# Query duplication for attention moved from the vector engine to GpSimd, with attention jobs, top-k rounds and GpSimd remainders re-placed

A Trainium2 kernel in raw Bass, reviewed for correctness before it was run.

## The reference

~~~python
import jax, jax.numpy as jnp
from jax import lax
import numpy as np
D_MODEL = 1024
BATCH = 1
SEQ = 512
DEPTH = 1
CHUNK = 64
Q_BLOCK = 64
ROPE_THETA = 500000.0
EPS = 1e-6
A_HEADS = 8
A_HEAD_DIM = 64
A_WIDTH = A_HEADS * A_HEAD_DIM
IDX_HEADS = 16
IDX_DIM = 64
TOPK_MAX = 256
B_HEADS = 4
B_HEAD_DIM = 128
B_WIDTH = B_HEADS * B_HEAD_DIM
CONV_WIDTH = 4
IN_SIZES = (
    A_WIDTH, A_WIDTH, A_WIDTH, A_WIDTH,
    IDX_HEADS * IDX_DIM, IDX_DIM, IDX_HEADS,
    B_WIDTH, B_WIDTH, B_WIDTH, B_WIDTH, B_WIDTH,
    B_HEADS, B_HEADS,
    D_MODEL, D_MODEL,
)
N_IN = sum(IN_SIZES)
kernel_name = 'hybrid_dsa_mlstm_gated_merge'
def rmsnorm(x, g):
    x32 = x.astype(jnp.float32)
    y = x32 * lax.rsqrt(jnp.mean(x32 * x32, axis=-1, keepdims=True) + EPS)
    return (y * g.astype(jnp.float32)).astype(x.dtype)
def head_norm(x, g):
    shp = x.shape
    x32 = x.astype(jnp.float32).reshape(shp[:-1] + (B_HEADS, B_HEAD_DIM))
    mu = jnp.mean(x32, axis=-1, keepdims=True)
    var = jnp.mean(jnp.square(x32 - mu), axis=-1, keepdims=True)
    y = ((x32 - mu) * lax.rsqrt(var + EPS)).reshape(shp)
    return (y * g.astype(jnp.float32)).astype(x.dtype)
def partial_rope(x, pos):
    d = x.shape[-1]
    rd = d // 4
    half = rd // 2
    inv = ROPE_THETA ** (-(jnp.arange(half, dtype=jnp.float32) * 2.0 / rd))
    ang = pos.astype(jnp.float32)[:, None] * inv[None, :]
    cos = jnp.cos(ang)[:, None, :]
    sin = jnp.sin(ang)[:, None, :]
    x32 = x.astype(jnp.float32)
    x1, x2, rest = x32[..., :half], x32[..., half:rd], x32[..., rd:]
    out = jnp.concatenate([x1 * cos - x2 * sin, x1 * sin + x2 * cos, rest], axis=-1)
    return out.astype(x.dtype)
def causal_conv(u, w, b):
    K = w.shape[0]
    S = u.shape[1]
    up = jnp.pad(u, ((0, 0), (K - 1, 0), (0, 0)))
    return sum(up[:, j:j + S] * w[j] for j in range(K)) + b
def dsa_attention(q, k, v, qi, ki, wi, k_sel):
    Bsz, S, H, Dh = q.shape
    nblk = S // Q_BLOCK
    kchunk = jnp.arange(S) // CHUNK
    ki32 = ki.astype(jnp.float32)
    def blocks(a):
        return jnp.moveaxis(a.reshape((Bsz, nblk, Q_BLOCK) + a.shape[2:]), 1, 0)
    qpos = jnp.arange(S).reshape(nblk, Q_BLOCK)
    def one_block(args):
        q_b, qi_b, wi_b, pos_b = args
        s_idx = jnp.einsum('bthd,bsd->bths', qi_b.astype(jnp.float32), ki32) * (IDX_DIM ** -0.5)
        score = jnp.einsum('bth,bths->bts', wi_b.astype(jnp.float32), jax.nn.relu(s_idx))
        qchunk = pos_b // CHUNK
        admissible = kchunk[None, :] <= qchunk[:, None]
        score = jnp.where(admissible[None], score, -jnp.inf)
        _, idx = lax.top_k(score, k_sel)
        valid = (idx // CHUNK) <= qchunk[None, :, None]
        k_g = jax.vmap(lambda kb, ib: kb[ib])(k, idx)
        v_g = jax.vmap(lambda vb, ib: vb[ib])(v, idx)
        logits = jnp.einsum('bthd,btjhd->bthj', q_b.astype(jnp.float32),
                            k_g.astype(jnp.float32)) * (Dh ** -0.5)
        logits = jnp.where(valid[:, :, None, :], logits, -jnp.inf)
        p = jax.nn.softmax(logits, axis=-1)
        out = jnp.einsum('bthj,btjhd->bthd', p, v_g.astype(jnp.float32))
        return out.astype(q.dtype)
    out = lax.map(one_block, (blocks(q), blocks(qi), blocks(wi), qpos))
    return jnp.moveaxis(out, 0, 1).reshape(Bsz, S, H * Dh)
def mlstm_chunkwise(q, k, v, log_i, log_f):
    Bsz, H, S, dk = q.shape
    dv = v.shape[-1]
    nc = S // CHUNK
    def to_chunks(a):
        a = a.astype(jnp.float32)
        return jnp.moveaxis(a.reshape((Bsz, H, nc, CHUNK) + a.shape[3:]), 2, 0)
    xs = (to_chunks(q), to_chunks(k), to_chunks(v), to_chunks(log_i), to_chunks(log_f))
    causal = jnp.tril(jnp.ones((CHUNK, CHUNK), dtype=bool))
    def step(carry, xc):
        C, n, m = carry
        qc, kc, vc, li, lf = xc
        b = jnp.cumsum(lf, axis=-1)
        D = jnp.where(causal, b[..., :, None] - b[..., None, :] + li[..., None, :], -jnp.inf)
        m_inter = b + m[..., None]
        m_t = jnp.maximum(m_inter, jnp.max(D, axis=-1))
        w_inter = jnp.exp(m_inter - m_t)
        P = jnp.exp(D - m_t[..., None])
        s_qk = jnp.einsum('bhtd,bhsd->bhts', qc, kc) * P
        num = (w_inter[..., None] * jnp.einsum('bhtd,bhde->bhte', qc, C)
               + jnp.einsum('bhts,bhse->bhte', s_qk, vc))
        den = w_inter * jnp.einsum('bhtd,bhd->bht', qc, n) + jnp.sum(s_qk, axis=-1)
        h = num / jnp.maximum(jnp.abs(den), jnp.exp(-m_t))[..., None]
        b_L = b[..., -1]
        g = b_L[..., None] - b + li
        m_new = jnp.maximum(b_L + m, jnp.max(g, axis=-1))
        decay = jnp.exp(b_L + m - m_new)
        wk = jnp.exp(g - m_new[..., None])
        C_new = decay[..., None, None] * C + jnp.einsum('bhs,bhsd,bhse->bhde', wk, kc, vc)
        n_new = decay[..., None] * n + jnp.einsum('bhs,bhsd->bhd', wk, kc)
        return (C_new, n_new, m_new), h
    init = (jnp.zeros((Bsz, H, dk, dv), jnp.float32),
            jnp.zeros((Bsz, H, dk), jnp.float32),
            jnp.zeros((Bsz, H), jnp.float32))
    _, hs = lax.scan(step, init, xs)
    return jnp.moveaxis(hs, 0, 2).reshape(Bsz, H, S, dv)
def setup_inputs(seed: int = 0) -> dict:
    key = jax.random.key(seed)
    ks = jax.random.split(key, 12)
    f32 = jnp.float32
    x = jax.random.normal(ks[0], (BATCH, SEQ, D_MODEL), f32)
    norm_g = 1.0 + 0.05 * jax.random.normal(ks[1], (DEPTH, D_MODEL), f32)
    w_in = jax.random.normal(ks[2], (DEPTH, D_MODEL, N_IN), f32) * D_MODEL ** -0.5
    conv_w = jax.random.normal(ks[3], (DEPTH, CONV_WIDTH, 2 * B_WIDTH), f32) * CONV_WIDTH ** -0.5
    conv_b = 0.02 * jax.random.normal(ks[4], (DEPTH, 2 * B_WIDTH), f32)
    b_igate = 0.1 * jax.random.normal(ks[5], (DEPTH, B_HEADS), f32)
    b_fgate = 3.0 + 3.0 * jax.random.uniform(ks[6], (DEPTH, B_HEADS), f32)
    head_norm_g = 1.0 + 0.05 * jax.random.normal(ks[7], (DEPTH, B_WIDTH), f32)
    w_branch_a = jax.random.normal(ks[8], (DEPTH, A_WIDTH, D_MODEL), f32) * A_WIDTH ** -0.5
    w_branch_b = jax.random.normal(ks[9], (DEPTH, B_WIDTH, D_MODEL), f32) * B_WIDTH ** -0.5
    w_out = jax.random.normal(ks[10], (DEPTH, D_MODEL, D_MODEL), f32) * D_MODEL ** -0.5
    final_norm_g = 1.0 + 0.05 * jax.random.normal(ks[11], (D_MODEL,), f32)
    return {'x': x, 'norm_g': norm_g, 'w_in': w_in, 'conv_w': conv_w, 'conv_b': conv_b,
            'b_igate': b_igate, 'b_fgate': b_fgate, 'head_norm_g': head_norm_g,
            'w_branch_a': w_branch_a, 'w_branch_b': w_branch_b, 'w_out': w_out,
            'final_norm_g': final_norm_g}
def reference(x, norm_g, w_in, conv_w, conv_b, b_igate, b_fgate, head_norm_g,
              w_branch_a, w_branch_b, w_out, final_norm_g):
    Bsz, S, _ = x.shape
    pos = jnp.arange(S)
    k_sel = min(TOPK_MAX, S // 4)
    offsets = np.cumsum(IN_SIZES)[:-1]
    for l in range(DEPTH):
        h = rmsnorm(x, norm_g[l])
        (a_q, a_k, a_v, a_z, i_q, i_k, i_w,
         b_q, b_k, b_v, b_z, b_o, b_i, b_f, g_a, g_b) = jnp.split(h @ w_in[l], offsets, axis=-1)
        q_a = partial_rope(a_q.reshape(Bsz, S, A_HEADS, A_HEAD_DIM), pos)
        k_a = partial_rope(a_k.reshape(Bsz, S, A_HEADS, A_HEAD_DIM), pos)
        v_a = a_v.reshape(Bsz, S, A_HEADS, A_HEAD_DIM)
        q_i = partial_rope(i_q.reshape(Bsz, S, IDX_HEADS, IDX_DIM), pos)
        k_i = partial_rope(i_k[:, :, None, :], pos)[:, :, 0]
        w_i = i_w * IDX_HEADS ** -0.5
        o_a = dsa_attention(q_a, k_a, v_a, q_i, k_i, w_i, k_sel)
        y_a = (o_a * jax.nn.silu(a_z)) @ w_branch_a[l]
        qk_b = jax.nn.silu(causal_conv(jnp.concatenate([b_q, b_k], axis=-1), conv_w[l], conv_b[l]))
        q_b, k_b = jnp.split(qk_b, 2, axis=-1)
        def heads(t):
            return t.reshape(Bsz, S, B_HEADS, B_HEAD_DIM).transpose(0, 2, 1, 3)
        log_i = (b_i + b_igate[l]).astype(jnp.float32).transpose(0, 2, 1)
        log_f = jax.nn.log_sigmoid((b_f + b_fgate[l]).astype(jnp.float32)).transpose(0, 2, 1)
        cell = mlstm_chunkwise(heads(q_b), heads(k_b) * B_HEAD_DIM ** -0.5, heads(b_v), log_i, log_f)
        cell = cell.transpose(0, 2, 1, 3).reshape(Bsz, S, B_WIDTH).astype(x.dtype)
        h_b = head_norm(jax.nn.sigmoid(b_o) * cell, head_norm_g[l])
        y_b = (h_b * jax.nn.silu(b_z)) @ w_branch_b[l]
        merged = jax.nn.sigmoid(g_a) * y_a + jax.nn.sigmoid(g_b) * y_b
        x = x + merged @ w_out[l]
    return rmsnorm(x, final_norm_g)
_drawn_inputs = setup_inputs
def setup_inputs(seed=0):
    import zlib
    import numpy as np
    out = dict(_drawn_inputs(seed))
    spreads = {}
    factors = {'conv_b': 8.0, 'b_igate': 8.0, 'head_norm_g': 3.752}
    for name, (base, spread) in spreads.items():
        noise = np.random.default_rng([zlib.crc32(name.encode()), seed]).standard_normal(out[name].shape)
        drawn = base * np.exp(spread * noise) if base else spread * noise
        out[name] = __import__('jax').numpy.asarray(drawn.astype(out[name].dtype))
    for name, factor in factors.items():
        out[name] = (out[name] * factor).astype(out[name].dtype)
    return out
~~~

## The kernel before

This version passed the check below.

Parts that the change does not touch are left out, as marked.

~~~python
from contextlib import ExitStack
import concourse.bass as bass
from concourse import mybir
ALU = mybir.AluOpType
ACT = mybir.ActivationFunctionType
F32 = mybir.dt.float32
F32R = mybir.dt.float32r
P = 128
D_MODEL = 1024
SEQ = 512
CHUNK = 64
EPS = 1e-6
A_HEADS, A_DIM = 8, 64
IDX_HEADS, IDX_DIM = 16, 64
B_HEADS, B_DIM = 4, 128
CONV_WIDTH = 4
TOPK = min(256, SEQ // 4)
ROPE_THETA = 500000.0
ROT = A_DIM // 4
HALF = ROT // 2
WIDTH = 512
TILES = SEQ // P
KT = D_MODEL // P
KW = WIDTH // P
SIZES = (("aq", 512), ("ak", 512), ("av", 512), ("az", 512), ("iq", 1024), ("ik", 64), ("iw", 16),
         ("bq", 512), ("bk", 512), ("bv", 512), ("bz", 512), ("bo", 512), ("bi", 4), ("bf", 4),
         ("ga", 1024), ("gb", 1024))
COL = {}
N_IN = 0
# ... lines 30 to 32 left out
SMALL_A = IDX_DIM + IDX_HEADS
SMALL = SMALL_A + 2 * B_HEADS
GROUPS = ("iq0", "iq1", "aq", "ak", "bq", "bk", "bv", "av", "bo", "bz", "az")
GROUP_COL = {"iq0": COL["iq"], "iq1": COL["iq"] + WIDTH, **{n: COL[n] for n in GROUPS[2:]}}
CHAN_GROUPS = ("bq", "bk")
UNITS = [("small", 0)] + [(g, j) for g in GROUPS for j in ((3, 2, 1) if g in ("iq0", "iq1") else range(TILES))]
UNIT = {u: n for n, u in enumerate(UNITS)}
N_IQ = 6
STAGED = [u for u in UNITS if u[0] in ("iq0", "iq1", "aq", "ak")]
SLOT = 1024
N_SMALL_SLOTS = 1
GATE0 = N_SMALL_SLOTS + 4 * len(GROUPS)
OUT0 = GATE0 + 3 * KT
N_SLOTS = OUT0 + KT
DVE_SLOTS = (0, OUT0 + 2, OUT0 + 4, OUT0 + 6, OUT0 + 7)
RAW = 3
LAST_PLACE = OUT0 + KT - 2
LATE0 = OUT0 + KT - 3
SPLIT = 7
RELUS = 4
def group_slot(g):
    return N_SMALL_SLOTS + 4 * GROUPS.index(g)
SCORES = [(i, h) for i in (3, 2, 1) for h in range(IDX_HEADS)]
ATTN = [(i, h) for i in range(TILES) for h in range(A_HEADS)]
def first_quarter(g):
    return 4 * [u[0] for u in UNITS].index(g)
def score_place(s):
    return first_quarter("iq1") + 4 + (4 * s) // 5
def attn_place(s):
    return first_quarter("bo") + 6 + s
SPLIT_AT = {attn_place(A_HEADS * i - 6) if i else attn_place(-2): i for i in range(TILES)}
def plan():
    at = {}
    def put(p, *job):
        at.setdefault(p, []).append(job)
    first = {g: first_quarter(g) for g in GROUPS}
    put(first["iq0"], "small_tok")
    put(first["iq0"] + 3, "ik_chan")
    put(first["iq0"] + 8, "gate_rows", 1)
    put(first["iq0"] + 8, "gate_rows", 0)
    put(first["iq1"] + 3, "gate_cols")
    for n, u in enumerate(STAGED):
        put(4 * UNIT[u] + 4 + 2, "stage_chan", n)
    for s in range(len(SCORES)):
        put(score_place(s), "score", s)
    for h in range(B_HEADS):
        p = first["av"] + 4 * h
        put(p, "decay_rows", h)
        put(p, "qk_b", h, 0)
# ... lines 82 to 84 left out
        for i in range(TILES):
            put(p + 4 + i, "pv_b", h, i)
    for p in range(len(ATTN) + 4):
        q = attn_place(p)
        if p >= 4:
            put(q, "pv_a", p - 4)
        if 2 <= p < len(ATTN) + 2:
            put(q, "probs_chan", p - 2)
        if p < len(ATTN):
            put(q, "qk_a", p)
    for j in range(TILES):
# ... lines 96 to 99 left out
SIDE, FIRST = plan()
OUT_UNITS = [(i, s, slice(s * WIDTH, (s + 1) * WIDTH)) for i in range(TILES) for s in range(2)][:-1] + \
    [(TILES - 1, 1, slice(WIDTH, WIDTH + WIDTH // 2)), (TILES - 1, 2, slice(WIDTH + WIDTH // 2, 2 * WIDTH))]
LAST_SIDE = ("out_a_chan", TILES - 1)
RING_OF = {"small_tok": "tr", "ik_chan": "tr", "gate_rows": "tr", "gate_cols": "tr", "stage_chan": "tr",
           "decay_rows": "tr", "probs_chan": "tr", "out_a_chan": "tr", "out_b_chan": "tr",
           "score": "q", "qk_b": "q", "qk_a": "q", "pv_b": "o", "pv_a": "o"}
def fills():
# ... lines 108 to 110 left out
    for job in [job for p in sorted(SIDE) for job in SIDE[p]] + [LAST_SIDE]:
        order[job] = len(order)
        ring = RING_OF[job[0]]
        if job[0] == "pv_a" and ATTN[job[1]][1]:
            bank[job] = bank[("pv_a", job[1] - 1)]
            before[job] = None
        else:
            bank[job] = n[ring] % 2
            before[job] = last.get((ring, bank[job]))
            n[ring] += 1
        last[(ring, bank[job])] = job
    return bank, before, order
BANK, BEFORE, ORDER = fills()
OUT_ORDER = sorted([("out_a_chan", j) for j in range(TILES)] + [("out_b_chan", j) for j in range(TILES)],
                   key=ORDER.get)
ROUNDS = TOPK // 8
def round_plan():
    at = {}
    start = score_place(IDX_HEADS - 1) + 1
    for r in range(ROUNDS):
        at.setdefault(start + 2 * r, []).append((3, r))
    pairs = start + 2 * ROUNDS
    assert pairs > score_place(len(SCORES) - 1)
    for r in range(ROUNDS):
        at.setdefault(pairs + 3 * r, []).append((2, r))
        at.setdefault(pairs + 3 * r, []).append((1, r))
    return at
TOPK_AT = round_plan()
NO_KEY = -3.0e38
TAKEN = -3.3e38
BETWEEN = -3.15e38
MASKED = -1.0e30
def hybrid_kernel(nc, x, norm_g, w_in, conv_w, conv_b, b_igate, b_fgate, head_norm_g,
                  w_branch_a, w_branch_b, w_out, final_norm_g, ident_d, rope_d, out):
    ctx = ExitStack()
    with ctx:
        def sem(name):
            return ctx.enter_context(nc.semaphore(name))
        top = [(nc.sbuf_base + 31) // 32 * 32]
        def zone(size):
# ... lines 151 to 216 left out
        PACKED = P * TILES * (TILES + 1) // 2
# ... lines 218 to 242 left out
        U_LEN = SEQ + CONV_WIDTH
# ... lines 244 to 248 left out
        assert z_b == z_a + 18432
        w_late = [at(f"w_late{n}", [P, SLOT], F32, place)
                  for n, place in enumerate((z_a + 16384, z_a + 20480, z_h + 8192))]
        x_norm = at("x_norm", [P, TILES, D_MODEL], F32, z_f)
        iq_parts = at("iq_parts", [P, 2, IDX_HEADS // 2, 3 * P], F32R, z_f)
# ... lines 254 to 268 left out
        pj = [ctx.enter_context(nc.psum_tensor(f"pj{b}", [P, WIDTH], F32)) for b in range(2)]
        tr = [ctx.enter_context(nc.psum_tensor(f"tr{b}", [P, WIDTH], F32)) for b in range(2)]
        qb = [ctx.enter_context(nc.psum_tensor(f"qb{b}", [P, WIDTH], F32)) for b in range(2)]
        ob = [ctx.enter_context(nc.psum_tensor(f"ob{b}", [P, WIDTH], F32)) for b in range(2)]
        start_banks = [pj[0], pj[1], tr[0], tr[1], qb[0], qb[1], ob[0], ob[1]]
        BANKS = {"tr": tr, "q": qb, "o": ob}
# ... lines 275 to 293 left out
        side_done = sem("side_done")
        small_copied = sem("small_copied")
        ik_ready = sem("ik_ready")
        ik_hi_made = sem("ik_hi_made")
        ik_lo_made = sem("ik_lo_made")
        v_ones_made = sem("v_ones_made")
        rows_read = sem("rows_read")
        gate_in = sem("gate_in")
        gate_ln = sem("gate_ln")
        gate_logs = sem("gate_logs")
        rows_ready = sem("rows_ready")
        gate_tok_made = sem("gate_tok_made")
        en_made = sem("en_made")
        rotated = sem("rotated")
        part_hi_made = sem("part_hi_made")
        part_lo_made = sem("part_lo_made")
        q_a_turned = sem("q_a_turned")
        q_hi_made = sem("q_hi_made")
        q_split = sem("q_split")
        relu_made = sem("relu_made")
        relu_used = sem("relu_used")
        conv_done = sem("conv_done")
        qk_b_ready = sem("qk_b_ready")
        decay_made = sem("decay_made")
        decay_cut = sem("decay_cut")
        sp_made = sem("sp_made")
        cell_made = sem("cell_made")
        gate_t_made = sem("gate_t_made")
        bo_scaled = sem("bo_scaled")
        zt_made = sem("zt_made")
        z_made = sem("z_made")
        probs_made = sem("probs_made")
        probs_t_made = sem("probs_t_made")
        o_a_made = sem("o_a_made")
        b_var_made = sem("b_var_made")
        b_root = sem("b_root")
        zg_scaled = sem("zg_scaled")
# ... lines 331 to 375 left out
        def out_bank(m):
            return (len(UNITS) + 2 * KT + m) % 2
        def wait_lo(eng, n):
            if n in DVE_SLOTS:
                eng.wait_ge(lo_by_dve, DVE_SLOTS.index(n) + 1)
            else:
                eng.wait_ge(lo_by_pool, sum(1 for m in range(n + 1) if m not in DVE_SLOTS))
        def remainder(eng, n):
            eng.wait_ge(hi_made, n + 1)
            m = slot_size(n)
            hi, lo = split_slot(n)
            eng.tensor_tensor(lo[:, 0:m], raw_slot(n)[:, 0:m], hi[:, 0:m].bitcast(F32), ALU.subtract).then_inc(lo_by_dve if n in DVE_SLOTS else lo_by_pool, 1)
        def slot_size(n):
            return KT * SMALL if n == 0 else SLOT
# ... lines 390 to 424 left out
        def wait_unit_read(eng, u):
            if u >= len(UNITS) + 2 * KT:
                eng.wait_ge(y_added, u - len(UNITS) - 2 * KT + 1)
            elif u >= len(UNITS):
                eng.wait_ge(sig_made, u - len(UNITS) + 1)
            elif UNITS[u][0] == "bo":
                eng.wait_ge(gate_t_made, UNITS[u][1] + 1)
            elif UNITS[u][0] in ("bz", "az"):
                eng.wait_ge(zt_made, u - UNIT[("bz", 0)] + 1)
            else:
                eng.wait_ge(unit_out, u + 1)
        def wait_slot_used(eng, n):
            if n < N_SMALL_SLOTS:
                eng.wait_ge(unit_full, 1)
            elif n < GATE0:
# ... lines 440 to 442 left out
                else:
                    eng.wait_ge(unit_full, max(u for u, v in enumerate(UNITS) if v[0] == GROUPS[g]) + 1)
            elif n < OUT0:
                c, q = divmod(n - GATE0, 3)
                if q < 2:
                    eng.wait_ge(unit_full, len(UNITS) + 2 * c + q + 1)
                else:
                    eng.wait_ge(branch_full, 2 * c + 2)
        def part(job, e):
            g, j = STAGED[job[1]]
            same, other = slice(e * A_DIM, (e + 1) * A_DIM), slice((1 - e) * A_DIM, (2 - e) * A_DIM)
            src = bank_of(job)[same, :].rearrange("p (b t) -> p b t", t=P)
            if g == "ak":
                cols = slice(j * P, (j + 1) * P)
                return src, k_parts[same, e, :, cols], k_parts[other, e, :, cols]
            b0 = 0 if g == "iq0" else 4
            cols = slice((j - 1) * P, j * P)
            return src, iq_parts[same, e, b0:b0 + 4, cols], iq_parts[other, e, b0:b0 + 4, cols]
        def part_unit(job):
            return job[1] if job[1] < N_IQ else job[1] - TILES
        def unit_slots(u):
            g, j = UNITS[u]
            if g == "small":
                return []
            n = group_slot(g) + 4
            if g in ("iq0", "iq1"):
                return {3: [n, n + 1], 2: [n + 2], 1: [n + 3]}[j]
            if g == "az":
                return [n + j] if j < 3 else []
            return [n + j]
        @block.sync
        def _(sp):
            w_in_k = w_in.rearrange("(k p) n -> p k n", p=P)
            wa_k = w_branch_a.rearrange("(k p) n -> p k n", p=P)
            wb_k = w_branch_b.rearrange("(k p) n -> p k n", p=P)
            x_t = x.rearrange("(t p) d -> p t d", p=P)
            for j in range(TILES):
                sp.dma_start(x_tok[:, j, :], x_t[:, j, :]).then_inc(x_in[j], 16)
            def load(n):
                r = raw_place(n)
                if RAW <= n < LATE0:
                    wait_lo(sp, n - RAW)
                raw = raw_slot(n)
                if n == 0:
                    small = raw[:, 0:KT * SMALL].rearrange("p (k n) -> p k n", n=SMALL)
                    sp.dma_start(small[:, :, 0:SMALL_A], w_in_k[:, :, COL["ik"]:COL["ik"] + SMALL_A])\
                        .then_inc(raw_in[r], 16)
                    sp.dma_start(small[:, :, SMALL_A:SMALL], w_in_k[:, :, COL["bi"]:COL["bi"] + 2 * B_HEADS])\
                        .then_inc(raw_in[r], 16)
# ... lines 492 to 508 left out
            for n in range(LATE0):
# ... lines 510 to 514 left out
                if n == RAW - 1:
# ... lines 516 to 519 left out
                    sp.dma_start(conv_w_col[:, :, :], conv_w).then_inc(late_in, 16)
                if n == group_slot("bo"):
                    sp.wait_ge(relu_used, len(SCORES))
                    sp.dma_start(norm_b_row[:, :], head_norm_g.partition_broadcast(P)).then_inc(norm_row_in, 16)
            wait_slot_used(sp, OUT0 - 2)
# ... lines 525 to 533 left out
        def raw_count(n):
            def dmas(m):
                return 2 if m == 0 or (GATE0 <= m < OUT0 and (m - GATE0) % 3 == 2) else 1
            return 16 * sum(dmas(m) for m in range(n + 1) if raw_place(m) == raw_place(n))
        @block.gpsimd
        def _(pool):
            pool.memset(one_col[:, :], 1.0)
            pool.memset(eps_col[:, 0:1], EPS)
            pool.memset(eps_col[:, 1:2], 4 * EPS).then_inc(eps_made, 1)
            pool.memset(mask0, 0.0).then_inc(pool_step, 1)
            pool.wait_ge(pool_step, 1)
            pool.memset(mask0[0:CHUNK, CHUNK:P], MASKED)
            pool.memset(conv_in[:, :, 0:CONV_WIDTH], 0.0).then_inc(pad_made, 1)
            def side(p):
                for job in SIDE.get(p, []):
                    if job[0] == "qk_b":
                        h, j = job[1:]
                        e = h * TILES + j
                        pool.wait_ge(decay_made, e + 1)
                        d = decay[:, e % 2, 0:P]
                        pool.affine_select(out=d, in_=d, compare_op=ALU.is_ge, fill=0.0, base=0,
                                           pattern=[[1, P]], channel_multiplier=-1).then_inc(decay_cut, 1)
            for n in range(N_SMALL_SLOTS, N_SMALL_SLOTS + 4):
                remainder(pool, n)
            for u, (g, j) in enumerate(UNITS):
                for n in unit_slots(u):
                    remainder(pool, n)
                for q in range(4):
                    side(4 * u + q)
                if (g, j) == ("bq", 0):
                    wait_full(pool, ("score", len(SCORES) - 1))
                    pool.memset(v_b[:, :, :, B_DIM:B_DIM + 1], 1.0).then_inc(v_ones_made, 1)
                if g == "bz":
                    if j == 0:
                        pool.wait_ge(norm_row_in, 16)
                    pool.wait_ge(zt_made, j + 1)
                    pool.tensor_tensor(gated[:, j % 2, :], gated[:, j % 2, :], norm_b_row[:, :], ALU.mult)\
                        .then_inc(zg_scaled, 1)
            for c in range(KT):
                for n in range(GATE0 + 3 * (c + 1), GATE0 + 3 * (c + 2)):
                    if n not in DVE_SLOTS:
                        remainder(pool, n)
                if c == KT - 1:
                    for n in range(OUT0 + 3, N_SLOTS):
                        if n not in DVE_SLOTS:
                            remainder(pool, n)
                pool.wait_ge(m_hi_made, c + 1)
                pool.tensor_tensor(m_lo[:, c, :], prod[:, c % 2, 0, :], m_hi[:, c, :].bitcast(F32), ALU.subtract)\
                    .then_inc(m_lo_made, 1)
        @block.scalar
        def _(act):
# ... lines 585 to 617 left out
            def job_side(job):
# ... lines 619 to 627 left out
                elif kind == "gate_cols":
                    act.wait_ge(gate_tok_made, 1)
                    act.activation(en_m[:, :, :], gate_tok[:, 1, :, :], ACT.Exp).then_inc(en_made, 1)
                elif kind == "stage_chan" and STAGED[job[1]][0] == "aq":
                    j = STAGED[job[1]][1]
                    wait_full(act, job)
# ... lines 634 to 636 left out
                elif kind == "stage_chan":
# ... lines 638 to 640 left out
                    for e in range(2):
                        src, hi, _ = part(job, e)
                        act.activation(hi, src, ACT.Copy).then_inc(part_hi_made, 1)
                elif kind == "score":
                    s = job[1]
# ... lines 646 to 681 left out
            def evacuate(u):
                g, j = UNITS[u]
                src = pj[u % 2]
                done = unit_out
                act.wait_ge(unit_full, u + 1)
                if g == "small":
                    act.activation(small_chan[:, :], src[0:SMALL, :], ACT.Copy).then_inc(done, 1)
                elif g in ("iq0", "iq1", "aq", "ak"):
                    n = STAGED.index((g, j))
                    if n >= 2:
# ... lines 692 to 694 left out
                elif g in CHAN_GROUPS:
                    b = j + (0 if g == "bq" else B_HEADS)
                    if b == 0:
                        wait_full(act, ("stage_chan", len(STAGED) - 1))
                        act.wait_ge(late_in, 16 * 5)
                    if b >= 2:
# ... lines 701 to 712 left out
                else:
                    n = 4 * ("bo", "bz", "az").index(g) + j
                    if 2 <= n < 2 + TILES:
                        act.wait_ge(bo_scaled, n - 1)
                    elif n >= 2 + TILES:
                        act.wait_ge(zt_made, n - 1 - TILES)
                    act.activation(gate_ring[n % 2][:, :], src[:, :], ACT.Tanh, scale=0.5).then_inc(gate_t_made, 1)
            def split_queries(i):
                if i == 0:
                    wait_full(act, ("pv_b", B_HEADS - 1, TILES - 1))
                if i >= 2:
                    wait_full(act, ("qk_a", A_HEADS * (i - 1) - 1))
                act.wait_ge(q_a_turned, i + 1)
                for e in range(2):
                    same = slice(e * A_DIM, (e + 1) * A_DIM)
                    act.activation(q_twice[same, i % 2, e, :, :], q_a[same, :, i * P:(i + 1) * P], ACT.Copy)\
                        .then_inc(q_hi_made, 1)
            def silu_conv(b):
                act.wait_ge(conv_done, b + 1)
                act.activation(qk_b[:, b, :], conv_acc[:, b % 2, :], ACT.Silu).then_inc(qk_b_ready, 1)
            for u, (g, j) in enumerate(UNITS):
                first_job = u == UNIT[("iq0", 3)]
                slots_at = 0 if first_job else 1 if u + 1 < len(UNITS) and UNITS[u + 1][0] != g else -1
                if slots_at < 0:
                    for n in unit_slots(u):
                        round_slot(n)
                for q in range(4):
                    if q == 3:
                        evacuate(u)
                    if 4 * u + q in SPLIT_AT:
                        split_queries(SPLIT_AT[4 * u + q])
                    for job in SIDE.get(4 * u + q, []):
                        job_side(job)
                    if q == slots_at:
                        for n in unit_slots(u):
                            round_slot(n)
                    if q == 3 and UNITS[u - 1][0] in CHAN_GROUPS:
                        b = UNITS[u - 1][1] + (0 if UNITS[u - 1][0] == "bq" else B_HEADS)
                        silu_conv(b)
                if (g, j) == ("bz", 0):
                    act.wait_ge(b_var_made, TILES)
                    act.activation(b_rstd[:, :, :], mean_var[:, :, :, 1], ACT.Sqrt, bias=eps_col[:, 1:2])\
                        .then_inc(b_root, 1)
            for c in range(KT):
                for n in range(GATE0 + 3 * (c + 1), GATE0 + 3 * (c + 2)):
                    round_slot(n)
                for s in range(2):
                    if c == KT - 1:
                        round_slot(OUT0 + 3 + s)
                    u = len(UNITS) + 2 * c + s
                    act.wait_ge(unit_full, u + 1)
                    if c >= 2:
                        act.wait_ge(sig_used, 2 * (c - 2) + s + 1)
                    if c == 0 and s == 0:
                        act.wait_ge(gated_made, 2 * TILES)
                    act.activation(sig[:, c % 2, s, :], pj[u % 2][:, :], ACT.Sigmoid).then_inc(sig_made, 1)
                    if c == 0 and s == 0:
                        job_side(LAST_SIDE)
                if c == KT - 1:
# ... lines 772 to 795 left out
        def _(dve):
# ... lines 797 to 801 left out
            for j in range(TILES):
                dve.wait_ge(x_root, j + 1)
                link(dve.reciprocal(rstd[:, j:j + 1], rstd[:, j:j + 1]))
                dve.tensor_scalar(x_norm[:, j, :], x_tok[:, j, :], rstd[:, j:j + 1], None, ALU.mult)\
                    .then_inc(x_scaled, 1)
            remainder(dve, 0)
            dve.wait_ge(const_in, 32)
            for k in range(KT):
                dve.wait_ge(h_hi_made, k + 1)
                dve.scalar_tensor_tensor(out=h_lo[:, k, :], in0=start_banks[k][:, :], scalar=norm_col[:, k:k + 1],
                                         in1=h_hi[:, k, :].bitcast(F32), op0=ALU.mult, op1=ALU.subtract)\
                    .then_inc(h_lo_made, 1)
            dve.wait_ge(late_in, 16 * 5)
# ... lines 815 to 842 left out
            def rows(job):
# ... lines 844 to 859 left out
                dve.scalar_tensor_tensor(out=nm_row[:, :], in0=nm_row[:, :], scalar=-1.0, in1=f_row[:, :],
                                         op0=ALU.mult, op1=ALU.subtract).then_inc(rows_ready, 1)
            def score_step(job):
                s = job[1]
# ... lines 864 to 885 left out
            def conv(b):
                if b == 0:
                    dve.wait_ge(pad_made, 1)
                wait_unit_read(dve, UNIT[("bq", 0)] + b)
                for t in range(CONV_WIDTH - 1):
                    ins = dve.scalar_tensor_tensor(
# ... lines 892 to 898 left out
            def job_side(job):
# ... lines 900 to 908 left out
                elif kind == "ik_chan":
                    dve.wait_ge(ik_hi_made, 1)
                    dve.tensor_tensor(ik_lo[:, :], bank_of(job)[:, :], ik_hi[:, :].bitcast(F32), ALU.subtract)\
                        .then_inc(ik_lo_made, 1)
                elif kind == "stage_chan" and STAGED[job[1]][0] != "aq":
                    for e in range(2):
                        src, hi, lo = part(job, e)
                        dve.wait_ge(part_hi_made, 2 * part_unit(job) + e + 1)
                        dve.tensor_tensor(lo, src, hi.bitcast(F32), ALU.subtract).then_inc(part_lo_made, 1)
                elif kind == "score":
                    score_step(job)
                elif kind == "qk_b":
# ... lines 921 to 924 left out
                    dve.wait_ge(decay_cut, e + 1)
                    if h >= 2 and j == 0:
                        wait_full(dve, ("pv_b", h - 2, TILES - 1))
                    dve.scalar_tensor_tensor(out=sp[:, h % 2, packed(j):packed(j) + w], in0=bank_of(job)[:, 0:w],
                                             scalar=float(B_DIM) ** -0.5, in1=decay[:, e % 2, 0:w],
                                             op0=ALU.mult, op1=ALU.mult).then_inc(sp_made, 1)
                elif kind == "qk_a":
# ... lines 932 to 938 left out
                    dve.tensor_tensor_reduce(out=probs[:, s % 2, 0:w], in0=bank_of(job)[:, 0:w], in1=mask,
                                             scale=-float(A_DIM) ** -0.5, scalar=3.0e38, op0=ALU.add, op1=ALU.min,
                                             accum_out=neg_max[:, s:s + 1]).then_inc(z_made, 1)
                elif kind == "probs_chan":
# ... lines 943 to 948 left out
                elif kind == "pv_a":
                    s = job[1]
                    i, h = ATTN[s]
                    if h == A_HEADS - 1:
                        wait_full(dve, job)
                        dve.wait_ge(probs_made, s + 1)
                        rec = p_rec[:, s - h:s + 1]
                        link(dve.reciprocal(rec, p_sum[:, s - h:s + 1]))
                        dve.tensor_tensor(o_a[:, i, :].rearrange("p (h d) -> p h d", d=A_DIM),
                                          bank_of(job)[:, :].rearrange("p (h d) -> p h d", d=A_DIM),
                                          rec.unsqueeze(2).to_broadcast([P, A_HEADS, A_DIM]), ALU.mult)\
                            .then_inc(o_a_made, 1)
                elif kind in ("out_a_chan", "out_b_chan"):
                    j = job[1]
                    n = OUT_ORDER.index(job)
                    hi, lo = (oa_hi, oa_lo) if kind == "out_a_chan" else (ob_hi, ob_lo)
                    dve.wait_ge(o_hi, n + 1)
                    dve.scalar_tensor_tensor(
                        out=lo[:, :, j * P:(j + 1) * P], in0=bank_of(job)[:, :].rearrange("p (b t) -> p b t", t=P),
                        scalar=0.5, in1=hi[:, :, j * P:(j + 1) * P].bitcast(F32), op0=ALU.mult, op1=ALU.subtract)\
                        .then_inc(o_lo, 1)
            def split_queries(i):
                for e in range(2):
                    same, other = slice(e * A_DIM, (e + 1) * A_DIM), slice((1 - e) * A_DIM, (2 - e) * A_DIM)
                    dve.wait_ge(q_hi_made, 2 * i + e + 1)
                    hi = q_twice[same, i % 2, e, :, :]
                    dve.tensor_tensor(q_lo[same, i % 2, :, :], q_a[same, :, i * P:(i + 1) * P], hi.bitcast(F32),
                                      ALU.subtract).then_inc(q_split, 1)
                    dve.tensor_copy(q_twice[other, i % 2, e, :, :], hi).then_inc(q_split, 1)
            def cell_scale():
                wait_read(dve, ("pv_b", B_HEADS - 1, TILES - 1))
                dve.wait_ge(en_made, 1)
                link(absolute(den[:, :, :], cell[:, :, :, B_DIM]))
                link(dve.tensor_tensor(den[:, :, :], den[:, :, :], en_m[:, :, :], ALU.max))
                link(dve.reciprocal(den[:, :, :], den[:, :, :]))
            def unit(u):
                g, j = UNITS[u]
                if g in ("iq0", "iq1", "aq", "ak"):
                    n = STAGED.index((g, j))
                    wait_unit_read(dve, u)
                    st = stage[:, n % 2, :].rearrange("p (h d) -> p h d", d=A_DIM)
                    cos = rope[:, j, 0, :].unsqueeze(1).to_broadcast([P, A_HEADS, ROT])
                    sin = rope[:, j, 1, :].unsqueeze(1).to_broadcast([P, A_HEADS, ROT])
                    rotate(st, st, rot_t[:, n % 2, :, :], cos, sin).then_inc(rotated, 1)
                    if n == 0:
                        forget_log()
                elif g in CHAN_GROUPS:
                    conv(j + (0 if g == "bq" else B_HEADS))
                elif g == "bo":
                    if j == 0:
                        cell_scale()
# ... lines 1000 to 1013 left out
                elif g in ("bz", "az"):
                    n = 4 * ("bo", "bz", "az").index(g) + j
                    m = n - 4
                    dve.wait_ge(gate_t_made, n + 1)
# ... lines 1018 to 1026 left out
                    else:
# ... lines 1028 to 1030 left out
                        for h in range(B_HEADS):
                            c = cell[:, j, h, 0:B_DIM]
                            ins = dve.tensor_scalar(c, c, mean_var[:, j, h, 0:1], b_rstd[:, j, h:h + 1],
                                                    ALU.subtract, ALU.mult)
                        link(ins)
                        dve.wait_ge(zg_scaled, j + 1)
                        dve.tensor_tensor(ring.rearrange("p (h d) -> p h d", d=B_DIM),
                                          ring.rearrange("p (h d) -> p h d", d=B_DIM), cell[:, j, :, 0:B_DIM],
                                          ALU.mult).then_inc(gated_made, 1)
            for u in range(len(UNITS)):
                for q in range(4):
                    p = 4 * u + q
                    if p in SPLIT_AT:
                        split_queries(SPLIT_AT[p])
                    for job in SIDE.get(p, []):
                        job_side(job)
# ... lines 1047 to 1073 left out
            for m, (i, piece, cols) in enumerate(OUT_UNITS):
                width = cols.stop - cols.start
                if cols.stop == D_MODEL:
# ... lines 1077 to 1079 left out
                    dve.tensor_scalar(out_ms[:, i:i + 1], out_sq[:, i, 0:1], 1.0 / D_MODEL, EPS, ALU.mult, ALU.add)\
                        .then_inc(y_ms, 1)
                dve.wait_ge(unit_full, len(UNITS) + 2 * KT + m + 1)
                if piece == 0 and i >= 2:
                    dve.wait_ge(y_scaled, i - 1)
# ... lines 1085 to 1099 left out
        def _(pe):
# ... lines 1101 to 1117 left out
            def side(job):
# ... lines 1119 to 1148 left out
                elif kind == "score":
# ... lines 1150 to 1154 left out
                    if s in (0, 8, 24, 40):
                        wait_read(pe, ("stage_chan", STAGED.index(("iq0" if h < 8 else "iq1", i))))
                    queries = iq_parts[:, h % 2, h // 2, (i - 1) * P:i * P]
                    pe.matmul(bank[:, 0:w], queries, ik_hi[:, 0:w], start=True, stop=False)
# ... lines 1159 to 1168 left out
                    ins = pe.matmul(bank[:, 0:SEQ - j * P], qk_b[:, B_HEADS + h, j * P:(j + 1) * P],
                                    qk_b[:, h, j * P:SEQ], start=True, stop=True)
                elif kind == "pv_b":
                    h, i = job[1:]
                    wait_read(pe, ("qk_b", h, i))
                    if h == 0 and i == 0:
                        pe.wait_ge(v_ones_made, 1)
                    for j in range(i + 1):
                        c = P * (TILES * j - j * (j - 1) // 2) + (i - j) * P
                        ins = pe.matmul(bank[:, 0:B_DIM + 1], sp[:, h % 2, c:c + P], v_b[:, j, h, :],
                                        start=(j == 0), stop=(j == i))
                elif kind == "qk_a":
                    s = job[1]
                    i, h = ATTN[s]
                    w = (i + 1) * P
                    if s == 0:
                        wait_read(pe, ("stage_chan", len(STAGED) - 1))
                    if h == 0:
                        pe.wait_ge(q_split, 4 * (i + 1))
                    e, b = h % 2, h // 2
                    r = slice(e * A_DIM, (e + 1) * A_DIM)
                    pe.matmul(bank[:, 0:w], q_twice[:, i % 2, e, b, :], k_parts[:, e, b, 0:w], start=True, stop=False)
                    ins = pe.matmul(bank[:, 0:w], q_lo[r, i % 2, b, :], k_parts[r, e, b, 0:w], start=False, stop=True)
                elif kind == "probs_chan":
                    s = job[1]
                    pe.wait_ge(probs_made, s + 1)
                    for j in range(ATTN[s][0] + 1):
                        ins = pe.transpose(bank[:, j * P:(j + 1) * P], probs[:, s % 2, j * P:(j + 1) * P], ident[:, :])
                elif kind == "pv_a":
                    s = job[1]
                    i, h = ATTN[s]
                    wait_read(pe, ("probs_chan", s))
                    for j in range(i + 1):
                        ins = pe.matmul(bank[:, h * A_DIM:(h + 1) * A_DIM], probs_t[:, s % 2, j * P:(j + 1) * P],
                                        v_a[:, j, h * A_DIM:(h + 1) * A_DIM], start=(j == 0), stop=(j == i))
                elif kind in ("out_a_chan", "out_b_chan"):
                    pe.wait_ge(gated_made, OUT_ORDER.index(job) + 1)
# ... lines 1206 to 1208 left out
                ins.then_inc(side_done, 1)
            for u, (g, j) in enumerate(UNITS):
                bank = pj[u % 2]
                if u >= 2:
                    wait_unit_read(pe, u - 2)
                if g == "small":
# ... lines 1215 to 1220 left out
                    continue
                units = [v for v in UNITS if v[0] == g]
                for q in range(4):
                    n = group_slot(g) + q
# ... lines 1225 to 1239 left out
            for c in range(KT):
                for s in range(2):
                    u = len(UNITS) + 2 * c + s
                    n = GATE0 + 3 * c + s
                    wait_unit_read(pe, u - 2)
# ... lines 1245 to 1247 left out
                    ins.then_inc(unit_full, 1)
                    if c == 0 and s == 0:
                        side(LAST_SIDE)
                n = GATE0 + 3 * c + 2
                wait_lo(pe, n)
                if c == 0:
                    pe.wait_ge(o_lo, 2 * TILES)
                for s, (hi, lo) in enumerate(((ob_hi, ob_lo), (oa_hi, oa_lo))[::-1]):
                    if c >= 2:
                        pe.wait_ge(sig_used, 2 * (c - 2) + s + 1)
# ... lines 1258 to 1262 left out
            for m, (i, piece, cols) in enumerate(OUT_UNITS):
                wait_unit_read(pe, len(UNITS) + 2 * KT + m - 2)
                t = slice(i * P, (i + 1) * P)
                bank = pj[out_bank(m)][:, 0:cols.stop - cols.start]
# ... lines 1267 to 1273 left out
_INS = ["x", "norm_g", "w_in", "conv_w", "conv_b", "b_igate", "b_fgate", "head_norm_g",
# ... lines 1275 to 1281 left out
def kernel(**inputs):
# ... lines 1283 to 1287 left out
    def give(name, a):
        arrays[name] = a
        args.append(nc.dram_tensor(name, a.shape, mybir.dt.from_np(a.dtype), kind="ExternalInput").ap())
# ... lines 1291 to 1301 left out
    args.append(nc.dram_tensor("out_0", (SEQ, D_MODEL), F32, kind="ExternalOutput").ap())
# ... lines 1303 to 1306 left out
~~~

## The change

The change takes load off the vector engine during attention. GpSimd now copies each rounded query half into the opposite 64 partitions of `q_twice`, while the vector engine only makes `q_lo`, and the tensor engine waits on a separate semaphore for each. Attention starts one quarter later to give GpSimd time. Top-k rounds are thinned out while the `ak` units run, and GpSimd takes its weight remainders at the same quarter at which the scalar engine rounds them.

~~~diff
--- before.py
+++ after.py
@@ -58,10 +58,10 @@
     return 4 * [u[0] for u in UNITS].index(g)
 def score_place(s):
     return first_quarter("iq1") + 4 + (4 * s) // 5
 def attn_place(s):
-    return first_quarter("bo") + 6 + s
-SPLIT_AT = {attn_place(A_HEADS * i - 6) if i else attn_place(-2): i for i in range(TILES)}
+    return first_quarter("bo") + 7 + s
+SPLIT_AT = {attn_place(A_HEADS * i - 6) if i else attn_place(-3): i for i in range(TILES)}
 def plan():
     at = {}
     def put(p, *job):
         at.setdefault(p, []).append(job)
@@ -126,11 +126,13 @@
 ROUNDS = TOPK // 8
 def round_plan():
     at = {}
     start = score_place(IDX_HEADS - 1) + 1
+    place = start
     for r in range(ROUNDS):
-        at.setdefault(start + 2 * r, []).append((3, r))
-    pairs = start + 2 * ROUNDS
+        at.setdefault(place, []).append((3, r))
+        place += 4 if first_quarter("ak") <= place < first_quarter("bq") else 2
+    pairs = place
     assert pairs > score_place(len(SCORES) - 1)
     for r in range(ROUNDS):
         at.setdefault(pairs + 3 * r, []).append((2, r))
         at.setdefault(pairs + 3 * r, []).append((1, r))
@@ -308,9 +310,10 @@
         part_hi_made = sem("part_hi_made")
         part_lo_made = sem("part_lo_made")
         q_a_turned = sem("q_a_turned")
         q_hi_made = sem("q_hi_made")
-        q_split = sem("q_split")
+        q_lo_made = sem("q_lo_made")
+        q_doubled = sem("q_doubled")
         relu_made = sem("relu_made")
         relu_used = sem("relu_used")
         conv_done = sem("conv_done")
         qk_b_ready = sem("qk_b_ready")
@@ -469,8 +472,12 @@
                 return {3: [n, n + 1], 2: [n + 2], 1: [n + 3]}[j]
             if g == "az":
                 return [n + j] if j < 3 else []
             return [n + j]
+        def slots_quarter(u):
+            if u == UNIT[("iq0", 3)]:
+                return 0
+            return 1 if u + 1 < len(UNITS) and UNITS[u + 1][0] != UNITS[u][0] else -1
         @block.sync
         def _(sp):
             w_in_k = w_in.rearrange("(k p) n -> p k n", p=P)
             wa_k = w_branch_a.rearrange("(k p) n -> p k n", p=P)
@@ -552,15 +559,27 @@
                         pool.wait_ge(decay_made, e + 1)
                         d = decay[:, e % 2, 0:P]
                         pool.affine_select(out=d, in_=d, compare_op=ALU.is_ge, fill=0.0, base=0,
                                            pattern=[[1, P]], channel_multiplier=-1).then_inc(decay_cut, 1)
+            def twice(i):
+                for e in range(2):
+                    same, other = slice(e * A_DIM, (e + 1) * A_DIM), slice((1 - e) * A_DIM, (2 - e) * A_DIM)
+                    pool.wait_ge(q_hi_made, 2 * i + e + 1)
+                    pool.tensor_copy(q_twice[other, i % 2, e, :, :], q_twice[same, i % 2, e, :, :])\
+                        .then_inc(q_doubled, 1)
             for n in range(N_SMALL_SLOTS, N_SMALL_SLOTS + 4):
                 remainder(pool, n)
             for u, (g, j) in enumerate(UNITS):
-                for n in unit_slots(u):
-                    remainder(pool, n)
+                if slots_quarter(u) < 0:
+                    for n in unit_slots(u):
+                        remainder(pool, n)
                 for q in range(4):
                     side(4 * u + q)
+                    if 4 * u + q in SPLIT_AT:
+                        twice(SPLIT_AT[4 * u + q])
+                    if q == slots_quarter(u):
+                        for n in unit_slots(u):
+                            remainder(pool, n)
                 if (g, j) == ("bq", 0):
                     wait_full(pool, ("score", len(SCORES) - 1))
                     pool.memset(v_b[:, :, :, B_DIM:B_DIM + 1], 1.0).then_inc(v_ones_made, 1)
                 if g == "bz":
@@ -730,11 +749,9 @@
             def silu_conv(b):
                 act.wait_ge(conv_done, b + 1)
                 act.activation(qk_b[:, b, :], conv_acc[:, b % 2, :], ACT.Silu).then_inc(qk_b_ready, 1)
             for u, (g, j) in enumerate(UNITS):
-                first_job = u == UNIT[("iq0", 3)]
-                slots_at = 0 if first_job else 1 if u + 1 < len(UNITS) and UNITS[u + 1][0] != g else -1
-                if slots_at < 0:
+                if slots_quarter(u) < 0:
                     for n in unit_slots(u):
                         round_slot(n)
                 for q in range(4):
                     if q == 3:
@@ -742,9 +759,9 @@
                     if 4 * u + q in SPLIT_AT:
                         split_queries(SPLIT_AT[4 * u + q])
                     for job in SIDE.get(4 * u + q, []):
                         job_side(job)
-                    if q == slots_at:
+                    if q == slots_quarter(u):
                         for n in unit_slots(u):
                             round_slot(n)
                     if q == 3 and UNITS[u - 1][0] in CHAN_GROUPS:
                         b = UNITS[u - 1][1] + (0 if UNITS[u - 1][0] == "bq" else B_HEADS)
@@ -968,14 +985,13 @@
                         scalar=0.5, in1=hi[:, :, j * P:(j + 1) * P].bitcast(F32), op0=ALU.mult, op1=ALU.subtract)\
                         .then_inc(o_lo, 1)
             def split_queries(i):
                 for e in range(2):
-                    same, other = slice(e * A_DIM, (e + 1) * A_DIM), slice((1 - e) * A_DIM, (2 - e) * A_DIM)
+                    same = slice(e * A_DIM, (e + 1) * A_DIM)
                     dve.wait_ge(q_hi_made, 2 * i + e + 1)
                     hi = q_twice[same, i % 2, e, :, :]
                     dve.tensor_tensor(q_lo[same, i % 2, :, :], q_a[same, :, i * P:(i + 1) * P], hi.bitcast(F32),
-                                      ALU.subtract).then_inc(q_split, 1)
-                    dve.tensor_copy(q_twice[other, i % 2, e, :, :], hi).then_inc(q_split, 1)
+                                      ALU.subtract).then_inc(q_lo_made, 1)
             def cell_scale():
                 wait_read(dve, ("pv_b", B_HEADS - 1, TILES - 1))
                 dve.wait_ge(en_made, 1)
                 link(absolute(den[:, :, :], cell[:, :, :, B_DIM]))
@@ -1183,9 +1199,10 @@
                     w = (i + 1) * P
                     if s == 0:
                         wait_read(pe, ("stage_chan", len(STAGED) - 1))
                     if h == 0:
-                        pe.wait_ge(q_split, 4 * (i + 1))
+                        pe.wait_ge(q_doubled, 2 * (i + 1))
+                        pe.wait_ge(q_lo_made, 2 * (i + 1))
                     e, b = h % 2, h // 2
                     r = slice(e * A_DIM, (e + 1) * A_DIM)
                     pe.matmul(bank[:, 0:w], q_twice[:, i % 2, e, b, :], k_parts[:, e, b, 0:w], start=True, stop=False)
                     ins = pe.matmul(bank[:, 0:w], q_lo[r, i % 2, b, :], k_parts[r, e, b, 0:w], start=False, stop=True)
~~~

## The check

The check is the build for the chip, then a run in the instruction-level simulator with its race detector on. The run must end, and the outputs must be finite and agree with the reference within bounds. The ways it can end:

A. it passes
B. a data race: two accesses to the same memory (SBUF, PSUM or DRAM) that nothing orders, a PSUM bank conflict among them
C. a semaphore race: a wait that different increments can meet, or an increment or clear that is not ordered with a wait and can change what the wait sees
D. deadlock or hang: instructions wait on each other for ever, whether the build finds the cycle, the simulator stops, or the run times out
E. NaN or inf turns up in an output or on the way
F. wrong values: finite, but they differ from the reference by more than the check allows
G. a read of memory that was never written or still holds another tile's data, or an access out of bounds
H. the build refuses the kernel: no space, an operand or instruction that the hardware rules do not allow, or a check of the builder such as low-precision accumulation
I. the chip stops the program with an error

## The review, before the run

**Places.** The units put `ak` at 44, `bq` at 60, `av` at 108, `bo` at 124, `bz` at 140 and `az` at 156, ending at 172. `SPLIT_AT` becomes 128, 133, 141, 149. `qk_a` runs at 131 to 162 and the last `pv_a` is at 166, so no attention job falls off the end.

**q_twice, halves in use.** The scalar engine writes `same`, GpSimd copies it into `other`, the vector engine reads `same`, and the tensor engine reads all 128 partitions.
- GpSimd waits `q_hi_made` at `2 * i + e + 1`, which is exactly the scalar engine's write for that `e`.
- The tensor engine waits both `q_doubled` and `q_lo_made` at `2 * (i + 1)`. Each has one producer and two increments per tile.
- The four writes for one tile hit distinct partition-half and `e` pairs, so none overlap.

**q_twice, reuse for i >= 2.** The scalar engine waits `wait_full(act, ("qk_a", A_HEADS * (i - 1) - 1))`, the last job of tile i-2. That job follows the tensor engine's waits on both new semaphores. GpSimd's old read and write and the vector engine's old read are therefore ordered before the overwrite.

**q_twice, first use.** The scalar engine waits for `("pv_b", 3, 3)`. That job needs the last `sp_made`, so it follows the vector engine's work through place 123, including the last top-k round. GpSimd inherits this order through `q_hi_made`. The aliased layout is not shown, so this rests on the wait alone.

**GpSimd instruction.** It copies F32R to F32R, 64 partitions to the other 64, shape [64, 4, 128], entirely in SBUF. The Trainium skill, "GPSIMD Engine Reference", warns that a GpSimd read of another core's preceding write needs a semaphore. Here the scalar engine wrote the source and the wait is present. GpSimd already feeds matmul operands such as `m_lo` and `v_b`. F32R as a GpSimd input is new among the lines shown, but the vector engine ran the same copy.

**Deadlock through the raw ring.** Load n waits for the remainder of n-3, so a stalled GpSimd can stall the scalar engine.
- At unit 32 GpSimd does remainder 38 and then `twice(0)`. The scalar engine rounds slot 38 and then splits. Slot 38 needs remainder 35, taken in unit 29.
- Slot 40, rounded in unit 34, needs 37, taken at the start of unit 31.
- Slot 41 needs 38, slot 42 needs 39 (start of unit 33, before `twice(1)`), slot 43 needs 40 and slot 44 needs 41. Each precedes any wait on a later scalar-engine event.
- Remainder 36 in unit 30 now follows two `decay_cut` jobs. The tensor engine first needs it at place 127, and the scalar engine rounds it after the same two jobs.

**Deadlock through the split.** Split 2 at 141 waits for `qk_a` 7 at 138, and split 3 at 149 waits for `qk_a` 15 at 146. The users are at 147 and 155. `twice(2)` comes before GpSimd's `zt_made` wait for `bz` 0. `twice(3)` comes after the one for `bz` 1. The vector engine can meet both without the later copy.

**Top-k.** Tile 3 rounds fall at 33 to 43 in steps of 2, then 45, 49, 53, 57, then 61 to 71. That is 16 rounds. `pairs` is 73, past the last score at 57, and the last pair is at 118. The mask for tile 1 is first needed at 139. The visible consumer of the masks is the vector engine, so its own order is kept.

**o_a and banks.** Tiles finish at 142, 150, 158 and 166, ahead of their `az` units at 156, 160, 164 and 168. `fills()` recomputes banks and predecessors from the new order, and the scalar, vector, tensor and GpSimd engines walk the same `SIDE` table.

**Other checks.** `slots_quarter` reproduces the scalar engine's former rule exactly. The visible use of `q_split` is replaced. The arithmetic is unchanged.

The least trusted places are `twice` on GpSimd (shifted partitions, F32R input) and the hidden aliasing around the later top-k rounds. No visible line breaks either.

A 82%, B 5%, C 1%, D 4%, E 1%, F 3%, G 1%, H 3%, I 0%.

Forecast: A

## The result

The version failed with a data race.

~~~text
RaceCondition: Serialization hazard (Pool instruction with Q7 core 4 writing SBUF partitions 64-79 then Pool instruction with Q7 core 0 writing SBUF partitions 64-79): the earlier instruction is Pool instruction #66 and engine Pool is only synchronized with Pool instructions through #64 when the current instruction issues; two Q7 cores both reading, or both writing, the same 16 SBUF partitions at the same time can corrupt data and hang the Pool engine (seen on trn2 hardware). Make the Pool engine wait for the earlier instruction's completion before it issues the current one.
Earlier instruction:
I-441 :  PL TensorTensor wait:S[hi_made]>=39 out=[dt.float32r@w_lo_53_set+3072:[[7168, 128], [1, 1024]]] in=[dt.float32@w_raw_51_set+2048:[[3072, 128], [1, 1024]], dt.float32@w_hi_52_set+3072:[[7168, 128], [1, 1024]]] op=AluOpType.subtract  update:S[lo_by_pool]++1
Current instruction:
I-443 :  PL TensorCopy wait:S[q_hi_made]>=1 out=[dt.float32r@q_twice_107_set+131072:[[2048, 64], [1, 512]]] in=[dt.float32r@q_twice_107_set:[[2048, 64], [1, 512]]]  update:S[q_doubled]++1
~~~

## The repair

A later version passed the same check. Against the failing version:

~~~diff
--- before.py
+++ after.py
@@ -554,34 +554,26 @@
             def side(p):
                 for job in SIDE.get(p, []):
                     if job[0] == "qk_b":
                         h, j = job[1:]
                         e = h * TILES + j
                         pool.wait_ge(decay_made, e + 1)
                         d = decay[:, e % 2, 0:P]
                         pool.affine_select(out=d, in_=d, compare_op=ALU.is_ge, fill=0.0, base=0,
                                            pattern=[[1, P]], channel_multiplier=-1).then_inc(decay_cut, 1)
-            def twice(i):
-                for e in range(2):
-                    same, other = slice(e * A_DIM, (e + 1) * A_DIM), slice((1 - e) * A_DIM, (2 - e) * A_DIM)
-                    pool.wait_ge(q_hi_made, 2 * i + e + 1)
-                    pool.tensor_copy(q_twice[other, i % 2, e, :, :], q_twice[same, i % 2, e, :, :])\
-                        .then_inc(q_doubled, 1)
             for n in range(N_SMALL_SLOTS, N_SMALL_SLOTS + 4):
                 remainder(pool, n)
             for u, (g, j) in enumerate(UNITS):
                 if slots_quarter(u) < 0:
                     for n in unit_slots(u):
                         remainder(pool, n)
                 for q in range(4):
                     side(4 * u + q)
-                    if 4 * u + q in SPLIT_AT:
-                        twice(SPLIT_AT[4 * u + q])
                     if q == slots_quarter(u):
                         for n in unit_slots(u):
                             remainder(pool, n)
                 if (g, j) == ("bq", 0):
                     wait_full(pool, ("score", len(SCORES) - 1))
                     pool.memset(v_b[:, :, :, B_DIM:B_DIM + 1], 1.0).then_inc(v_ones_made, 1)
                 if g == "bz":
                     if j == 0:
                         pool.wait_ge(norm_row_in, 16)
@@ -740,18 +732,22 @@
                 if i == 0:
                     wait_full(act, ("pv_b", B_HEADS - 1, TILES - 1))
                 if i >= 2:
                     wait_full(act, ("qk_a", A_HEADS * (i - 1) - 1))
                 act.wait_ge(q_a_turned, i + 1)
                 for e in range(2):
                     same = slice(e * A_DIM, (e + 1) * A_DIM)
                     act.activation(q_twice[same, i % 2, e, :, :], q_a[same, :, i * P:(i + 1) * P], ACT.Copy)\
                         .then_inc(q_hi_made, 1)
+                for e in range(2):
+                    same, other = slice(e * A_DIM, (e + 1) * A_DIM), slice((1 - e) * A_DIM, (2 - e) * A_DIM)
+                    act.activation(q_twice[other, i % 2, e, :, :], q_a[same, :, i * P:(i + 1) * P], ACT.Copy)\
+                        .then_inc(q_doubled, 1)
             def silu_conv(b):
                 act.wait_ge(conv_done, b + 1)
                 act.activation(qk_b[:, b, :], conv_acc[:, b % 2, :], ACT.Silu).then_inc(qk_b_ready, 1)
             for u, (g, j) in enumerate(UNITS):
                 if slots_quarter(u) < 0:
                     for n in unit_slots(u):
                         round_slot(n)
                 for q in range(4):
                     if q == 3:
~~~

## Which parts matter

Each of these was run through the same check:

- only the part of the repair at lines 577 to 578 (from `if 4 * u + q in SPLIT_AT:`) of the failing version: deadlocked ("DeadlockException: Deadlock detected! / simulate(): machine quiescent with 22 timeline(s) still parked — deadlock: /   core 0 I-1059: parked on DeviceAcquire { device: Engine { engine: Activation, component: WAIT_STAGE }, role: OTHER, parts: DeviceParts { mask: 65535, mode: 0 } }")
- only the part of the repair at lines 749 to 749 (from `def silu_conv(b):`) of the failing version: failed with a data race, as before
- the repair without its part at lines 563 to 568 (from `def twice(i):`) of the failing version: passed the check
- the repair without its part at lines 749 to 749 (from `def silu_conv(b):`) of the failing version: deadlocked ("DeadlockException: Deadlock detected! / simulate(): machine quiescent with 22 timeline(s) still parked — deadlock: /   core 0 I-1059: parked on DeviceAcquire { device: Engine { engine: Activation, component: WAIT_STAGE }, role: OTHER, parts: DeviceParts { mask: 65535, mode: 0 } }")

## Why

The fault is the partition shift of the new GpSimd copy. No GpSimd wait separates it from the instruction before it.

`pool.tensor_copy(q_twice[other, i % 2, e, :, :], q_twice[same, i % 2, e, :, :])` has `same` = partitions 0-63 and `other` = 64-127 for e = 0. The message shows this in the current instruction: the input starts at offset 0, and the output starts at 131072 = 64 * 2048, which is partition 64. Its wait, `q_hi_made` >= 1, matches `2 * i + e + 1` only for i = 0, e = 0, so it is the first copy of `twice(0)`. The checker has Q7 core 0 writing partitions 64-79 there.

The earlier instruction waits `hi_made` >= 39. In `remainder` that is `n + 1`, so n = 38. `group_slot("bo")` is 1 + 4 * 8 = 33, and `unit_slots` adds 4 + j, so slot 38 is taken in unit 32, ("bo", 1). That unit is followed by another `bo` unit, so `slots_quarter` gives -1 and the remainder runs before the quarter loop. `SPLIT_AT` holds `attn_place(-3)` = 124 + 7 - 3 = 128, quarter 0 of the same unit. The first `qk_b` job of each head is at place 108, 112, 116 or 120, and the last `pv_b`, which waits for ("qk_b", 3, 3), is at 127. No `qk_b` job is therefore left at 128, and `side(128)` issues nothing on GpSimd. The remainder and the copy are therefore consecutive. The remainder spans 128 partitions, and core 4 writes its share at 64-79.

The copy's only wait is on the scalar engine. On the lines shown, the scalar engine rounds slot 38 but does not wait for that slot's `lo_by_pool` before it raises `q_hi_made`. The tool agrees: the remainder is instruction #66, and Pool is synchronized only through #64. Cores 4 and 0 may thus write the same 16 partitions at once. The hazard goes by partition, and the message claims no shared bytes.

The repair drops the GpSimd copy. The scalar engine instead fills `q_twice[other, ...]` straight from `q_a[same, ...]` and raises `q_doubled` itself. The runs decide which lines count:
- Removing only the call at 577-578 deadlocks. In code order the tensor engine waits `q_doubled` at tile 0, h = 0 of `qk_a`, and no line that still runs raises it.
- Adding only the scalar copies at 749 leaves the race, because `twice` still runs.
- The repair without 749 deadlocks for the same missing increment.
- The repair that keeps `def twice` passes, so removing the definition is tidying.

In this repair the removal of the call and the new producer are needed together. This is a cure: the `twice` copies, the only shifted GpSimd instructions on the lines shown, no longer run. The new `attn_place`, `round_plan` and `slots_quarter` stay in the passing version.

A GpSimd wait before each copy on the previous instruction's completion, with one after the copies before the next GpSimd instruction, is the course the message points to (not run).

The evidence does not settle whether the e = 1 copy or the instruction after the copies would also be refused, since the tool stopped at the first hazard. It also does not say which code line I-1059 is in the deadlocks.

## On a chip

It can fail there: the tool message says that two Q7 cores writing the same 16 partitions at once "can corrupt data and hang the Pool engine (seen on trn2 hardware)". The Trainium skill, "GPSIMD Engine Reference", supports the overlap itself, since a core starts its next instruction while others may still be finishing the last one. The write-against-write harm rests on the message alone, and no chip run is shown.

## The review in hindsight

The step that went wrong is: "warns that a GpSimd read of another core's preceding write needs a semaphore. Here the scalar engine wrote the source and the wait is present." It tested only the source of the copy, and only for read-after-write. It took for granted that a destination in different bytes cannot collide with the previous GpSimd instruction.

The review already held both halves. Its deadlock section says "At unit 32 GpSimd does remainder 38 and then `twice(0)`", and its closing names "shifted partitions". It did not join them.

The code would have shown the overlap. `remainder` writes all 128 partitions and increments `lo_by_pool`. For e = 0, `twice` then writes 64-127 from 0-63 and waits on `q_hi_made` alone. Nothing shown makes the scalar engine raise that semaphore after the remainder of slot 38 has finished. The other GpSimd instructions visible in full start their inputs and outputs at partition 0, so among the lines shown these copies were the first to let a core write outside its own 16.

The exact rule, two cores both reading or both writing the same 16 partitions at the same time, comes from the tool message. The page says that the cores run ahead of each other and warns of stale reads, which was enough to raise B well above 5%. The review did name `twice` on GpSimd among its least trusted places, and that one was right.

## What to carry to other kernels

When a copy moves to GpSimd, compare the start partitions of its input and output with those of its neighbours in the GpSimd stream. If they differ, a Q7 core may write outside its usual 16 partitions, as here, and a wait on the engine that produced the data need not order it against the previous GpSimd instruction. Check its neighbours in the GpSimd stream, reads against reads and writes against writes included, by partition group as well as by address, and wait for their completion or give the copy to another engine. When a producer is removed, move its semaphore increments with it, since dropping only the call deadlocked here.
